# A change to a kernel

A Trainium2 kernel in raw Bass. Each change is traced through the code before it is run; then its result is given, and at the end why.

## The inputs

From the reference program:

~~~python
D_MODEL = 1024
BATCH = 1
SEQ = 512
DEPTH = 1
EPS = 1e-6
N_MOD = 6
CONV_WIDTH = D_MODEL
CONV_KERNEL = 31
MLSTM_HEADS = 4
MLSTM_HEAD_DIM = D_MODEL // MLSTM_HEADS
MLSTM_WIDTH = MLSTM_HEADS * MLSTM_HEAD_DIM
QK_CONV = 4
CHUNK = 64
D_FF = ((8 * D_MODEL + 3 * 256 - 1) // (3 * 256)) * 256
N_GLU = 2 * CONV_WIDTH
N_QK = 2 * MLSTM_WIDTH
N_V = MLSTM_WIDTH
N_O = MLSTM_WIDTH
N_IF = 2 * MLSTM_HEADS
N_MERGE = 2 * D_MODEL
N_IN = N_GLU + N_QK + N_V + N_O + N_IF + N_MERGE
IN_SPLITS = (N_GLU, N_GLU + N_QK, N_GLU + N_QK + N_V, N_GLU + N_QK + N_V + N_O,
             N_GLU + N_QK + N_V + N_O + N_IF)
F_BIAS_OFFSET = N_GLU + N_QK + N_V + N_O + MLSTM_HEADS
PLE_DIM = 256
D_MIX = D_MODEL
RET_HEADS = 4
RET_HEAD_DIM = 128
RET_WIDTH = RET_HEADS * RET_HEAD_DIM
RET_CHUNK = 128
MLA_HEADS = 8
MLA_NOPE_DIM = 64
MLA_ROPE_DIM = 32
MLA_QK_DIM = MLA_NOPE_DIM + MLA_ROPE_DIM
MLA_V_DIM = 64
MLA_WIDTH = MLA_HEADS * MLA_V_DIM
MLA_Q_LORA = 384
MLA_KV_LORA = 256
def setup_inputs(seed=0):
    out = dict(first_inputs(seed))
    for name, value in second_inputs(seed + 1).items():
        if name != "x":
            out[name + "_2"] = value
    return out
def setup_inputs(seed=0):
    import zlib
    import numpy as np
    out = dict(_drawn_inputs(seed))
    spreads = {}
    factors = {'conv_dw_b': 7.233,
     'conv_ln_b': 8.0,
     'b_conv_pw': 8.0,
     'qk_conv_b': 8.0,
     'mlstm_norm_g': 3.301,
     'mla_q_norm_2': 6.58,
     'mla_kv_norm_2': 4.16,
     'ple_norm_2': 3.585,
     'b_ple_gate_2': 8.0,
     'ret_gn_w_2': 8.0}
    for name, (base, spread) in spreads.items():
        noise = np.random.default_rng([zlib.crc32(name.encode()), seed]).standard_normal(out[name].shape)
        drawn = base * np.exp(spread * noise) if base else spread * noise
        out[name] = __import__('jax').numpy.asarray(drawn.astype(out[name].dtype))
    for name, factor in factors.items():
        out[name] = (out[name] * factor).astype(out[name].dtype)
    return out
~~~

## The kernel

This version passes the check below. Parts that the changes do not touch are left out, as marked.

~~~python
from contextlib import ExitStack
import numpy as np
import concourse.bass as bass
from concourse import mybir
ALU = mybir.AluOpType
ACT = mybir.ActivationFunctionType
AX = mybir.AxisListType
F32 = mybir.dt.float32
F32R = mybir.dt.float32r
I32 = mybir.dt.int32
D, S, T = 1024, 512, 4
NF = 2816
NFT = NF // 128
EPS = 1e-6
BIG = 1e30
CHUNK = 8
NRAW, NSPL, NT = 4, 3, 6
VEC = {}
_at = 0
for _name, _n in [("b_ada", 48), ("g_mix", 8), ("b_glu", 16), ("b_qk", 16), ("b_o", 8), ("b_mg", 16),
                  ("b_if", 1), ("dw_b", 8), ("ln_g", 8), ("ln_b", 8), ("b_pw", 8), ("qk_b", 16), ("ml_g", 8),
                  ("g_ffn", 8), ("g_fin", 8), ("g_pre", 8), ("ret_g", 4), ("g_q", 3), ("g_kv", 2), ("g_post", 8),
                  ("g_pf", 8), ("g_pof", 8), ("g_ple", 8), ("b_pg", 8), ("dw_w", 248), ("qk_w", 64)]:
    VEC[_name] = _at
    _at += _n
NVEC = _at
CONST = {"ident": 0, "mbig": 128, "mneg": 256, "invr": 384, "invm": 385, "sgr": 386, "sgm": 387}
NCONST = 388
TWO_PI_1 = 6.28125
TWO_PI_2 = float(np.float32(int((2 * np.pi - TWO_PI_1) * 2 ** 21) / 2 ** 21))
TWO_PI_3 = float(np.float32(2 * np.pi - TWO_PI_1 - TWO_PI_2))
# ... lines 32 to 38 stand in the diff
    def __init__(self, first, n):
        self.free = [(first + i, ()) for i in range(n)]
    def take(self):
        return self.free.pop(0)
    def give(self, i, *labels):
        self.free.append((i, labels))
class Signals:
    def __init__(self, make, known):
        self.make, self.known = make, known
        self.sems, self.count, self.now = {}, {}, {}
    def sem(self, name):
        if name not in self.sems:
            self.sems[name] = self.make(name)
        return self.sems[name]
    def up(self, name, *labels, by=1):
        self.count[name] = self.count.get(name, 0) + by
        for label in labels:
            assert label not in self.now, label
            self.now[label] = (name, self.count[name])
        return self.sem(name), by
    def at(self, *label):
        if not self.known:
            return None
        name, value = self.known[label]
        return self.sem(name), value
class Waited:
    def __init__(self, e, signals):
        self.e, self.had = e, {}
    def wait_ge(self, *pairs):
        for pair in pairs:
            if pair is None:
                continue
            sem, value = pair
            if self.had.get(sem, 0) < value:
                self.had[sem] = value
                self.e.wait_ge(sem, value)
def plan():
    steps = []
    def add(name, *args):
        steps.append((name, args))
    main, misc, tmp = Ring(0, 4), Ring(4, 4), Ring(0, NT)
    small_at, kept = [0], [0]
    def scratch(n):
        if small_at[0] + n > 256:
            small_at[0] = 0
        small_at[0] += n
        return small_at[0] - n
    def keepc(n):
        kept[0] += n
        assert kept[0] <= 176
        return kept[0] - n
    def fence(name):
        add("fence", name)
    units = []
    W = {"cut": 0, "used": 0, "finished": 0, "ahead": 4, "loaded": 0}
    lo_engine = ["dve"]
    def load():
# ... lines 96 to 102 stand in the diff
        was = lo_engine[0]
        lo_engine[0] = eng or was
        while W["cut"] < W["finished"] + W["ahead"] + more:
            split()
        lo_engine[0] = was
    def take(name, tile, first, size):
        units.append((name, tile, first, size))
        W["used"] += 1
        ready()
# ... lines 112 to 128 stand in the diff
            spare.pop(0)()
    def between():
        while later_ops and later_ops[0][0] <= tick[0]:
            later_ops.pop(0)[1]()
        tick[0] += 1
        step(rate[0])
        due[0] += rate[1]
        background(int(due[0]))
        due[0] -= int(due[0])
    tiles = [0]
    def new_tile():
        tiles[0] += 1
        return tiles[0] - 1
    def gemm(src, tile_no, kt, acts, evac):
        b, free = main.take()
        g = new_tile()
        k0 = 0
        while k0 < kt:
            kn = min(CHUNK, kt - k0)
            n = take(src, tile_no, k0 * 128, kn * 128)
            for ka in range(0, kn, 4):
                kb = min(ka + 4, kn)
                add("hl", b, acts, n, ka * 128, k0 + ka, k0 + kb, free)
                if ka == 0:
                    ready(more=1)
                if kb - ka == 4:
                    between()
            last = k0 + kn == kt
            add("lo", b, acts, n, 0, k0, k0 + kn, last, [("unit", n)] + [("tile", g)] * last)
            done()
            k0 += kn
            if k0 < kt:
                between()
        freed = evac(b, g)
        if freed is not None:
            main.give(b, *freed)
        between()
    def small(src, unit, count, kt, acts, evac):
        st = {}
        def tile(c):
            if c == 0:
                st["n"] = take(src, unit, 0, count * kt * 128)
            n = st["n"]
            b, free = main.take()
            g = new_tile()
            add("hl", b, acts, n, c * kt * 128, 0, kt, free)
            if c == count - 1:
                ready(more=1)
            add("lo", b, acts, n, c * kt * 128, 0, kt, True, [("tile", g)] + [("unit", n)] * (c == count - 1))
            if c == count - 1:
                done()
            main.give(b, *evac(unit * count + c, b, g))
            between()
        return [lambda c=c: tile(c) for c in range(count)]
    def gemms(jobs, acts, together=2, hook=None, feed=None):
        group = []
        for src, tile_no, evac, then in jobs[:together]:
            b, free = main.take()
            group.append([b, free, take(src, tile_no, 0, 1024), new_tile(), evac, then])
        for k in range(9):
            if feed:
                feed(k)
            for b, free, n, g, _, _ in group:
# ... lines 192 to 200 left out
        if hook:
            parts = hook()
            next(parts)
            src, tile_no, evac, then = jobs[together]
            held = []
            gemm(src, tile_no, 8, acts, lambda b, g: held.append((b, g)))
            next(parts, None)
            group.append([held[0][0], (), None, held[0][1], evac, then])
        for b, _, _, g, evac, then in group:
            freed = evac(b, g)
            if freed is not None:
                main.give(b, *freed)
# ... lines 213 to 215 left out
        for src, tile_no, evac, then in jobs[len(group):]:
            gemm(src, tile_no, 8, acts, evac)
            if then:
                then()
    def gemm_tok(src, block, kt, acts, evac):
        banks = [main.take() for _ in range(T)]
# ... lines 222 to 233 left out
        for t in range(T):
            main.give(banks[t][0], *evac(t, banks[t][0], g))
        between()
    class SumSq:
# ... lines 238 to 241 left out
        def add(self, src, after, scale=None, eng="dve", last=False):
            if last:
                self.j, free = tmp.take()
                add("square", self.name, self.n, self.j, free, src, after, scale)
            elif self.n == 0:
                add("square", self.name, 0, self.a, self.free, src, after, scale)
                self.t = ("sq", self.name, 0)
            else:
                j, free = tmp.take()
                add("square", self.name, self.n, j, free, src, after, scale)
                add("sum", self.name, self.n, self.a, j, self.t, eng)
                self.t = ("ss", self.name, self.n)
                tmp.give(j, self.t)
            self.n += 1
            return ("sq", self.name, self.n - 1)
        def columns(self):
            b, bfree = misc.take()
# ... lines 259 to 269 left out
    def spread(name, src, after):
        b, bfree = misc.take()
        add("spread", name, src, b, bfree, after)
        return b
    def root_of(ss, width):
        b = ss.columns()
        r = rsqrt(ss.name, ("bank", b), T, 1.0 / width, [("cols", ss.name)])
        misc.give(b, ("rs", ss.name))
        return r
    def rows_of(ss, width):
        return spread(ss.name, ("small", root_of(ss, width)), [("rs", ss.name)])
    def in_turn(n, first, second):
        for i in range(n + 1):
            if i < n:
                first(i)
            if i:
                second(i - 1)
    def normed(name, n, b, after):
        js = [None] * n
        def first(i):
            js[i], free = tmp.take()
            add("norm", name, i, js[i], free, b, after)
        def second(i):
            add("normlo", name, i, js[i])
            tmp.give(js[i], ("hi", name, i), ("lo", name, i))
        in_turn(n, first, second)
        misc.give(b, ("norm", name, n - 1))
    add("begin")
    add("ada_load", 0)
    for _ in range(NRAW):
        load()
    for p in range(1, 4):
        add("ada_load", p)
    gmix = keepc(8)
    ss = SumSq("x0")
    for i in range(8):
        ss.add(("XT", i), [("x", 0, i)])
    add("csil", 0)
    add("mod_dots", 0)
    b0 = rows_of(ss, D)
    low = {}
    def mod_pair(p):
        if p:
            add("mod_dots", p)
        low[p] = [tmp.take() for _ in range(2)]
        for z in range(2):
            add("norm", "n1", 2 * p + z, *low[p][z], b0, [])
    def mod_low(p):
        for z in range(2):
            add("normlo", "n1", 2 * p + z, low[p][z][0])
            tmp.give(low[p][z][0], ("hi", "n1", 2 * p + z), ("lo", "n1", 2 * p + z))
    split()
    split()
    mod_pair(0)
    mod_low(0)
# ... lines 325 to 330 stand in the diff
            if k < 4:
                mod_pair(k // 2 + 2)
            else:
                add("zero_pads")
        if k == 6:
            ready(more=1)
            W["ahead"] = NSPL - 1
            misc.give(b0, ("norm", "n1", 7))
    def ada_more(count):
        for u in ada_left:
            nxt = u + 2 if u < 6 or 22 <= u < 30 else u + 6 if 8 <= u < 18 else None
            if nxt:
                add("ada_more", nxt)
        ada_left.clear()
        for _ in range(count):
            add("ada", ada_at[0])
            ada_left.append(ada_at[0])
            ada_at[0] += 1
    ada_at, ada_left = [0], []
    total = {}
    def conv_sum(i):
        if i == 1:
            total["j"], free = tmp.take()
            add("conv_sum", 1, total["j"], 0, 1, free)
            return
        add("conv_sum", i - 1, total["j"], None, i - 1, ())
        add("conv_sum", i, total["j"], None, i, ())
    def glu(i):
        pending = {}
        def keep(b, g):
            pending["v"] = (b, g)
            return None
        def evac(b, g):
            j, free = tmp.take()
            v, gv = pending["v"]
            add("glu", i, b, g, j, free)
            if i < 7:
                later_ops.append((tick[0] + 1, lambda: product(v, j)))
            else:
                product(v, j)
            tmp.give(j, ("conv_in", i))
            main.give(v, ("conv_in", i))
            return [("glu_gate", i)]
        def product(v, j):
            add("glu_mul", i, v, j)
            if i % 2:
                spare.extend(sums)
                sums.clear()
                if i < 7:
                    sums.append(lambda: conv_sum(i))
                spare.extend([lambda z=z, j=j: add("tap", i - 1 + z, j)
                             for j in range(31) for z in range(2)])
        return [("w_in", i, keep, None), ("w_in", 8 + i, evac, None)]
    sums = []
    rate[:] = [0, 2.4]
    gemms([job for i in range(8) for job in glu(i)], "n1", 4, feed=mod_feed)
    rate[:] = [1, 3.2]
    fence("v")
    add("v_begin")
    for blk in range(2):
        def evac(t, b, g):
            add("v", blk, t, b, g)
            return [("v", blk, t)]
        gemm_tok("w_v", blk, 8, "n1", evac)
    def gates(b, g):
        j, free = tmp.take()
        k, free2 = tmp.take()
        add("gates", b, g, j, free, k, free2)
        forget.extend((j, k))
# ... lines 400 to 405 stand in the diff
        yield
        add("log_forget", *forget)
        for j in forget:
            tmp.give(j, ("lf",))
        k1, free = tmp.take()
        fence("decay")
        add("decay_begin", k1, free, mus)
        for t in range(T):
            add("decay", t, k1, mus)
            yield
        tmp.give(k1, ("decay", 3))
        for k in range(T):
            add("decay_rows", k)
            yield
        for _ in range(5):
            yield
        b, free = misc.take()
        add("decay_cols", b, free, cb, gd)
        misc.give(b, ("cb",), ("gd",))
    side.append(decays())
    fence("qk")
    xp_free = [[("zpad", 1)], [("zpad", 1)]]
    qk_used, held = [[], []], {"scored": 0}
    hm_ready = [False] * 8
    def qk_tile(h, z, i, toks, after):
        def evac(b, g):
            s = z % 2
            j, free = tmp.take()
            add("qk", h, z, i, s, b, g, j, free, xp_free[s])
            xp_free[s] = [("qk_conv", h, z, 3)]
            def silu():
                add("qk_silu", h, z, j, after)
                tmp.give(j, ("qk", h, z))
                toks.append(("qk", h, z))
            later_ops.append((tick[0] + 1, silu))
# ... lines 441 to 458 stand in the diff
            j, freej = tmp.take()
            add("score", h, k, s, b, free, j, freej, jm, jd, cb)
            tmp.give(j, ("sc", h, k))
            misc.give(b, ("sc", h, k))
            if weigh:
                add("weigh", *weigh)
            weigh = (h, k, off, b, j)
# ... lines 466 to 473 stand in the diff
        held["scored"] = h + 1
        for t in range(T):
            b, free = misc.take()
# ... lines 477 to 502 stand in the diff
    def gate_mul(v, i):
        def evac(b, g):
            j, free = tmp.take()
            add("gate_mul", v, i, b, g, j, free)
            tmp.give(j, ("hm", v + 1, i))
            return [("hm_gate", v, i)]
        return evac
    def layer_norm():
# ... lines 511 to 518 stand in the diff
        misc.give(b, ("ln_mean",))
        tmp.give(total["j"], ("ln_mm",))
        ss = SumSq("ln")
        add("ln_sub", 0, i1)
        for z in range(8):
# ... lines 524 to 536 stand in the diff
        fence("ln")
        for z in range(9):
            if z < 8:
                add("ln_out", z, b)
# ... lines 541 to 557 stand in the diff
        def evac(b, g):
            add("gc", i, b, g)
            return [("gc", i)]
        return evac
    rate[:] = [1, 0]
    add("csil", 1)
    add("ada_more", 0)
    add("ada_more", 1)
    for i in range(8):
        gemm("w_in", 40 + i, 8, "n1", gc_evac(i))
        ada_more(1)
    flush()
    fence("pw")
    def pw_evac(i):
        def evac(b, g):
            j, free = tmp.take()
            add("pw", i, b, g, j, free)
            if i < 6:
                ada_more(1)
            add("pw_lo", i, j)
            tmp.give(j, ("hi", "z", i), ("lo", "z", i))
            return [("pw", i)]
        return evac
    for u in range(8, 14):
        add("ada_more", u)
    gemms([("w_pw", i, pw_evac(i), None) for i in range(8)], "a")
    rate[:] = [0, 0]
    ss = SumSq("x1")
    def out_evac(i):
        def evac(b, g):
            add("out", i, b, g)
            ss.add(("XT", i), [("x", 1, i)], last=i == 7)
            return [("x", 1, i)]
        return evac
    gemms([("w_out", i, out_evac(i), lambda: ada_more(2 if ada_at[0] < 24 else 0)) for i in range(8)], "z", 0)
    gffn, gg = keepc(8), keepc(8)
    add("gains", gffn, gg)
    def ffn_up(which, acts, names, hook=None):
        jobs = []
        def part(i):
            pend = {}
            def keep(b, g):
                pend["j"], free = tmp.take()
                add("up_gate", which, i, b, g, pend["j"], free)
                return [("up_gate", which, i)]
            def evac(b, g):
                add("up", which, i, b, g, pend["j"])
                tmp.give(pend["j"], ("hi", f"m{which}", i), ("lo", f"m{which}", i))
                return [("up", which, i)]
            return [(*names(i, 0), keep, None), (*names(i, 1), evac, None)]
        for i in range(NFT):
            jobs += part(i)
        if which == 1:
            jobs = [(*job[:3], lambda: ada_more(1 if ada_at[0] < 32 else 0)) if n % 2 else job
                    for n, job in enumerate(jobs)]
# ... lines 613 to 617 left out
        j, free = tmp.take()
# ... lines 619 to 649 left out
    side.append(rotary())
    rate[0] = 1
    for i in range(8):
        gemm("w_down1", i, NFT, "m1", down_evac(i))
    flush()
    rcol = keepc(4)
    def final_rows():
# ... lines 657 to 659 left out
        misc.give(b1, ("rs", "x2"))
        v, v2 = scratch(4), scratch(4)
        add("fin_cols", r1, v, v2, b2)
        misc.give(b2, ("fin", 1))
# ... lines 664 to 669 left out
        misc.give(b, ("rrow", 1))
        yield
        b = spread("x2", ("small", r1), [("rs", "x2")])
        for i in range(8):
            add("fin_x", i, b)
            if i == 7:
                misc.give(b, ("x", 3, 7))
# ... lines 677 to 682 left out
    side.append(final_rows())
    rate[:] = [1, 0]
# ... lines 685 to 692 left out
    for i in range(3):
        gemm("w_in2", 12 + i, 8, "n3", scaled("CQ", i, ssq))
    for i in range(2):
        gemm("w_in2", 15 + i, 8, "n3", scaled("CKV", i, sskv))
    def rope_rows(name, dst, b, after):
        j, free = tmp.take()
# ... lines 699 to 703 left out
    def kr_evac(b, g):
        freed = rope_rows("kr", ("KR", 0), b, [("tile", g)])
        add("kr_scale")
        return freed
    gemm("w_kr", 0, 8, "n3", kr_evac)
    def rope_full(name, h):
        def evac(b, g):
# ... lines 711 to 715 left out
            return [("turned", name, h, 2)]
        return evac
    def rotated(h):
        gemm("w_in2", h, 8, "n3", rope_full("rq", h))
        gemm("w_in2", 4 + h, 8, "n3", rope_full("rk", h))
# ... lines 721 to 726 left out
    side.append(latent_norm(ssq, 3, "cq"))
    side.append(latent_norm(sskv, 2, "kv"))
    rotated(0)
    flush()
    rate[0] = 0
# ... lines 732 to 750 left out
    def mla_scores(n):
        h, t = divmod(n, T)
        b, free = misc.take()
# ... lines 754 to 756 left out
        misc.give(b, ("mla_exp", h, t))
    def mla_turn(n):
        h, t = divmod(n, T)
        b, free = misc.take()
        add("mla_turn", h, t, b, free, exps[n])
        tmp.give(exps[n], ("mla_tr", h, t))
        misc.give(b, ("mla_pt", h, t))
    def mla_values(n):
        h, t = divmod(n, T)
        if t == 0:
            vbank[h] = main.take()
        add("mla_value", h, t, *vbank[h])
        if t == 3:
            add("mla_out", h, vbank[h][0], rsum, ri)
            main.give(vbank[h][0], ("mo", h))
    ret = {"scored": 0, "done": 0}
    rotated_n = [1]
    def ret_head(h):
        off = 0
        for k in range(T):
            b, free = misc.take()
            add("ret_score", h, k, off, b, free)
            misc.give(b, ("rs_sc", h, k))
# ... lines 780 to 785 left out
        b, free = main.take()
# ... lines 787 to 794 left out
        main.give(b, ("ry", h))
        ret["done"] = h + 1
    def attention():
        current = None
        n = 0
        while n < 37 or ret["done"] < 4:
            if current is None and ret["done"] < 4 and rotated_n[0] > ret["done"]:
                current = ret_head(ret["done"])
            for _ in range(2 if n % 6 == 5 else 1):
# ... lines 804 to 810 left out
            if current is not None and next(current, True):
                current = None
            yield
    side.append(attention())
    rate[0] = 1
    for h in range(1, 4):
        while h > 1 and ret["scored"] < h - 1:
            step()
        rotated(h)
        rotated_n[0] = h + 1
    def rg_evac(i):
        def evac(b, g):
            j, free = tmp.take()
            b2, free2 = misc.take()
            add("rg", i, b, g, j, free, b2, free2)
            misc.give(b2, ("rg", i))
# ... lines 827 to 829 left out
    for i, scored, finished in ((0, 3, 1), (2, 3, 3), (1, 4, 2), (3, 4, 4)):
        while ret["scored"] < scored or ret["done"] < finished:
            step()
        gemm("w_in2", 8 + i, 8, "n3", rg_evac(i))
# ... lines 834 to 836 left out
    for i in range(4):
        b, free = misc.take()
        add("mix_mla", i, b, free)
        misc.give(b, ("lo", "mix", 4 + i))
    rate[0] = 0
# ... lines 842 to 845 left out
            after = ss.add(("bank", b), [("tile", g)], eng="pool", last=i == 7)
# ... lines 847 to 849 left out
    def join_in_turn(name, b, then, later):
        def first(i):
# ... lines 852 to 855 left out
        for i in range(9):
            if i < 8:
                first(i)
# ... lines 859 to 861 left out
        misc.give(b, ("join", name, 7))
    def join(*args):
        for _ in join_in_turn(*args):
# ... lines 865 to 885 left out
    for i in range(5, 8):
        e_products[i]()
        next(joined)
    for _ in joined:
# ... lines 890 to 893 left out
    def ffn_rows():
# ... lines 895 to 898 left out
        misc.give(b, ("rrow", 2))
# ... lines 900 to 902 left out
        misc.give(b, ("rs", "e"))
# ... lines 904 to 906 left out
    for i in range(8):
        gemm("w_down", i, NFT, "m2", branch("FFO", i, ssf))
# ... lines 909 to 911 left out
    def e_rows():
# ... lines 913 to 915 left out
        misc.give(b, ("es", 7))
# ... lines 917 to 925 left out
    return [s for s in steps if s[0] not in ("load", "split") or s[1][0] < len(units)], units
def program(nc, A, out, known):
    steps, units = plan()
    ctx = ExitStack()
    with ctx:
        G = Signals(lambda name: ctx.enter_context(nc.semaphore(name)), known)
        up, at = G.up, G.at
        def each(labels):
            return [at(*label) for label in labels]
# ... lines 935 to 937 left out
        P_ = [ctx.enter_context(nc.psum_tensor(f"bank{i}", [128, 512], F32)) for i in range(8)]
# ... lines 939 to 947 left out
        C_ = place("consts", o, [128, NCONST]); o += (NCONST * 4 + 31) // 32 * 32
# ... lines 949 to 956 left out
        SPH.append(place("sph_first", o, [128, 1024], F32R))
        SPL.append(place("spl_first", o + 4224, [128, 1024], F32R))
        SPH.append(place("sph_second", o - 4224, [128, 1024], F32R))
# ... lines 960 to 962 left out
        TMP = [place(f"tmp{i}", o + 2048 * i, [128, S]) for i in range(NT)]; o += 2048 * NT
# ... lines 964 to 973 left out
        HM = place("hm", B + 66560, [128, 8, S])
        SC = place("sc", B + 82944, [128, 1280])
        SPL.append(place("spl_second", B + 82944, [128, 1024], F32R))
# ... lines 977 to 995 left out
        KR = place("kr", B + 59392, [128, S])
# ... lines 997 to 1022 left out
        HALVES = {"n1": (HH, HL), "z": (HH, HL), "n2": (HH, HL), "n3": (HH, HL), "mix": (HH, HL), "n4": (HH, HL),
# ... lines 1024 to 1049 left out
        lo_of = {n: eng for name, (n, *eng) in ((s, a) for s, a in steps if s == "split") for eng in eng}
# ... lines 1051 to 1067 left out
        def _(e):
            w = Waited(e, G)
            def begin():
# ... lines 1071 to 1077 left out
                e.dma_start(C_[:], A["consts"]).then_inc(*up("d_consts", ("consts",), by=16))
            def load(n):
                name, tile, first, size = units[n]
                if n >= NRAW:
                    w.wait_ge(at("wh", n - NRAW), at("wl", n - NRAW))
                e.dma_start(raw(n), A[name][tile, :, first:first + size]).then_inc(
# ... lines 1084 to 1134 left out
        def _(e):
# ... lines 1136 to 1181 left out
            def spread(name, src, b, bfree, after):
                r = columns_of(src, T)
                w.wait_ge(*each(after), at("consts"), *each(bfree))
# ... lines 1185 to 1187 left out
            def decay_cols(b, free, cb, gd):
                w.wait_ge(at("rowc", 9), at("m_true"), at("consts"), *each(free))
# ... lines 1190 to 1195 left out
            def m_rows(h, b, free, j, freej, jd, freed):
                w.wait_ge(at("decay", 3), at("sel"), *each(free))
                e.matmul(P_[b][:], SEL[:, h, :], MROW[:], start=True, stop=True).then_inc(*up("s_rows", ("m_mm", h)))
# ... lines 1199 to 1258 left out
            run({"hl": hl, "lo": lo, "tok": tok, "columns": columns, "columns_two": columns_two, "spread": spread, "decay_cols": decay_cols, "m_rows": m_rows, "score": score,
# ... lines 1260 to 1263 left out
        def _(e):
            w = Waited(e, G)
            up, fence = follow("ACT")
            def split(n, eng):
# ... lines 1268 to 1271 left out
                if eng == "dma":
# ... lines 1273 to 1316 left out
            def m_rows(h, b, free, j, freej, jd, freed):
                w.wait_ge(at("m_mm", h), *each(freej))
                e.activation(TMP[j][:], P_[b][:], ACT.Copy).then_inc(*up("s_weight", ("m_rows", h)))
            def score(h, k, s, b, free, j, freej, jm, jd, cb):
                w.wait_ge(at("dm", h), at("m_rows", h), at("cb"), *each(freej))
# ... lines 1322 to 1337 left out
            def turn(h, d, b, free):
                w.wait_ge(at("hm_tr", h, d), *fenced("qk"))
                e.activation(HM[:, 2 * h + d, :], P_[b][:], ACT.Copy, scale=vec("ml_g", 2 * h + d)).then_inc(
                    *up("s_head", ("hm", 0, 2 * h + d)))
            def gate_mul(v, i, b, g, j, free):
                w.wait_ge(at("tile", g), *each(free))
                bias = vec("b_mg", 8 + i) if v else vec("b_o", i)
                e.activation(TMP[j][:], P_[b][:], ACT.Sigmoid, bias=bias).then_inc(*up("s_gate", ("hm_gate", v, i)))
# ... lines 1346 to 1359 left out
            def norm(name, i, j, free, b, after):
                w.wait_ge(at("norm", name, i))
                if name in ("n1", "n2"):
# ... lines 1363 to 1457 left out
            run({"split": split, "csil": csil, "square": square, "rsqrt": rsqrt, "glu": glu, "gates": gates, "decay_cols": decay_cols, "qk": qk,
                 "qk_silu": qk_silu, "m_rows": m_rows, "score": score, "vals": vals, "head_scale": head_scale, "turn": turn,
                 "gate_mul": gate_mul, "gc": gc, "ln_mean": ln_mean, "ln_out": ln_out, "pw": pw, "norm": norm,
# ... lines 1461 to 1465 left out
        def _(e):
            w = Waited(e, G)
            up, fence = follow("DVE")
            def split(n, eng):
# ... lines 1470 to 1513 left out
            def conv_sum(i, j, first, z, free):
                a = TMP[j][:]
                w.wait_ge(at("tap", z, 30))
                if first is not None:
                    w.wait_ge(at("tap", 0, 30), *each(free))
                    ins = e.tensor_tensor(a, CO[:, 0, :], CO[:, 1, :], ALU.add)
                else:
                    w.wait_ge(at("conv_sum", z - 1))
                    ins = e.tensor_tensor(a, a, CO[:, z, :], ALU.add)
                ins.then_inc(*up("s_conv", ("conv_sum", z)))
            def v(blk, t, b, g):
                half = slice(blk * 512, (blk + 1) * 512)
                w.wait_ge(at("tile", g), at("vb"), *fenced("v"))
                e.tensor_tensor(VT[:, t, 2 * blk:2 * blk + 2, 0:256], P_[b][:].rearrange("p (a b) -> p a b", a=2),
                                VB[:, half].rearrange("p (a b) -> p a b", a=2), ALU.add).then_inc(
                    *up("s_vtok", ("v", blk, t)))
            def log_forget(j, k):
                p = slice(32, 36)
                w.wait_ge(at("gate", 4), *fenced("v"))
                e.scalar_tensor_tensor(LF[:], TMP[j][p, :], 0.0, TMP[k][p, :], ALU.min, ALU.subtract).then_inc(
                    *up("s_decay", ("lf",)))
            def decay(t, k1, mus):
                q, last = token(t), slice((t + 1) * 128 - 1, (t + 1) * 128)
                m0, m1 = KEEP[0:4, mus + t:mus + t + 1], KEEP[0:4, mus + t + 1:mus + t + 2]
                w.wait_ge(at("gate", 0), at("lf"), at("one_row"), at("mu0"))
                if t:
                    w.wait_ge(at("decay", t - 1))
                e.tensor_tensor_scan(BR[:, q], TMP[k1][0:4, 0:128], LF[:, q], 0.0, ALU.mult, ALU.add).then_inc(
                    *up("s_decay", ("b_row", t)))
                w.wait_ge(at("b_row", t))
                e.tensor_tensor(CR[:, q], IR[:, q], BR[:, q], ALU.subtract).then_inc(*up("s_decay", ("c_row", t)))
                w.wait_ge(at("c_row", t))
                e.tensor_tensor_scan(MROW[:, q], CR[:, q], CR[:, q], m0, ALU.max, ALU.max).then_inc(
                    *up("s_decay", ("m_row", t)))
                w.wait_ge(at("m_row", t))
                e.tensor_tensor(m1, MROW[:, last], BR[:, last], ALU.add).then_inc(*up("s_decay", ("decay", t)))
            def decay_rows(k):
                n = sum(T - i for i in range(k))
                for t in range(k, T):
                    if t == k:
                        w.wait_ge(at("decay", 3))
                        ins = e.tensor_copy(ROWC[:, n, :], CR[:, token(k)])
                    else:
                        w.wait_ge(at("rowc", n - 1))
                        ins = e.tensor_scalar(ROWC[:, n, :], ROWC[:, n - 1, :], BR[:, t * 128 - 1:t * 128], None,
                                              ALU.add)
                    ins.then_inc(*up("s_decay", ("rowc", n)))
                    n += 1
                if k == T - 1:
                    e.tensor_tensor(IR[:], MROW[:], BR[:], ALU.add).then_inc(*up("s_decay", ("m_true",)))
            def decay_cols(b, free, cb, gd):
                w.wait_ge(at("decay_tr"))
                e.tensor_copy(keep(cb, 40), P_[b][:, 0:40]).then_inc(*up("s_decay", ("cb",)))
            def qk(h, z, i, s, b, g, j, free, xp_free):
                for k in range(1, 4):
                    wt = V_[:, VEC["qk_w"] + 4 * i + k:VEC["qk_w"] + 4 * i + k + 1]
                    w.wait_ge(at("qk_conv", h, z, k - 1))
# ... lines 1571 to 1579 stand in the diff
                wide = (T - k) * 128
                w.wait_ge(at("sc_mm", h, k), at("exp", h, k))
                if h:
                    w.wait_ge(at("vals", h - 1, 3))
                e.scalar_tensor_tensor(SC[:, off:off + wide], P_[b][:, 0:wide], 0.0625, TMP[j][:, 0:wide], ALU.mult,
                                       ALU.mult).then_inc(*up("s_head_d", ("sc", h, k)))
            def head_norm(h, cols, gd):
                st, ag, den, r, v2, ww, u = cols
                for t in range(T):
                    w.wait_ge(at("ht", h, t))
                    e.bn_stats(sm(st + 6 * t, 6), HT[:, t, 0:256]).then_inc(*up("s_head_d", ("h_st", h, t)))
                for t in range(T):
                    w.wait_ge(at("h_st", h, t))
                    e.bn_aggr(sm(ag + 2 * t, 2), sm(st + 6 * t, 6)).then_inc(*up("s_head_d", ("h_ag", h, t)))
                var = sm(ag, 8).rearrange("p (t two) -> p t two", two=2)[:, :, 1]
                gcol = keep(gd, 16).rearrange("p (t h) -> p t h", h=4)[:, :, h]
                e.scalar_tensor_tensor(sm(den, 4), HT[:, :, 256], -1.0, HT[:, :, 256], ALU.mult, ALU.max).then_inc(
                    *up("s_head_d", ("h_qn", h)))
                w.wait_ge(at("h_qn", h), at("gd"))
                e.tensor_tensor(sm(den, 4), sm(den, 4), gcol, ALU.max).then_inc(*up("s_head_d", ("h_den", h)))
                w.wait_ge(at("h_den", h))
                e.reciprocal(sm(r, 4), sm(den, 4)).then_inc(*up("s_head_d", ("h_r", h)))
                w.wait_ge(at("h_r", h))
                e.tensor_tensor(sm(v2, 4), sm(r, 4), sm(r, 4), ALU.mult).then_inc(*up("s_head_d", ("h_r2", h)))
                w.wait_ge(at("h_r2", h))
                e.tensor_tensor(sm(ww, 4), sm(v2, 4), var, ALU.mult).then_inc(*up("s_head_d", ("hw", h)))
            def head_scale(h, cols, rr):
                st, ag, den, r, v2, ww, u = cols
                mean = sm(ag, 8).rearrange("p (t two) -> p t two", two=2)[:, :, 0]
                w.wait_ge(at("rs", ("head", h)))
                e.tensor_tensor(sm(u, 4), sm(r, 4), sm(rr, 4), ALU.mult).then_inc(*up("s_head_d", ("h_u", h)))
                w.wait_ge(at("h_u", h))
                e.scalar_tensor_tensor(sm(v2, 4), mean, -1.0, sm(u, 4), ALU.mult, ALU.mult).then_inc(
                    *up("s_head_d", ("h_shift", h)))
            def gate_mul(v, i, b, g, j, free):
                w.wait_ge(at("hm_gate", v, i), at("hm", v, i))
                e.tensor_tensor(HM[:, i, :], HM[:, i, :], TMP[j][:], ALU.mult).then_inc(
                    *up("s_merge", ("hm", v + 1, i)))
            def ln_sub(z, i1):
                w.wait_ge(at("ln_mean"))
                e.tensor_tensor(CO[:, z, :], CO[:, z, :], TMP[i1][:], ALU.subtract).then_inc(
                    *up("s_norm", ("ln_sub", z)))
            def ln_out(z, b):
                w.wait_ge(at("rows", "ln"), at("ln_sub", z))
                e.tensor_tensor(CO[:, z, :], CO[:, z, :], P_[b][:], ALU.mult).then_inc(*up("s_norm", ("ln_mul", z)))
            def ln_cut(z):
                w.wait_ge(at("ln_act", z), *fenced("ln"))
                e.tensor_copy(AH[:, z, :], CO[:, z, :]).then_inc(*up("s_cut", ("hi", "a", z)))
                w.wait_ge(at("hi", "a", z))
                e.tensor_tensor(AL[:, z, :], CO[:, z, :], AH[:, z, :].bitcast(F32), ALU.subtract).then_inc(
                    *up("s_cut", ("lo", "a", z)))
            def pw(i, b, g, j, free):
                w.wait_ge(at("tile", g), at("gc", i), *each(free))
                e.scalar_tensor_tensor(TMP[j][:], P_[b][:], vec("b_pw", i), GC[:, i, :], ALU.add, ALU.mult).then_inc(
                    *up("s_merge", ("pw", i)))
                w.wait_ge(at("pw", i), at("hm", 2, i))
# ... lines 1636 to 1650 left out
            def norm(name, i, j, free, b, after):
                if name == "n1":
# ... lines 1653 to 1666 left out
            def normlo(name, i, j):
                h, low = HALVES[name]
                if i % 2 and name != "n1":
                    return
                w.wait_ge(at("hi", name, i))
                if name in ("n1", "n2"):
# ... lines 1673 to 1700 left out
            def rot_turns(z, m, j, k):
                ang, kk = TRIG[:, 2 * z, :], TMP[j][:]
                by = (2048.0, 1.0)[m]
                if m == 0:
                    w.wait_ge(at("rot_pos"), at("consts"), *fenced("rot"))
# ... lines 1706 to 1714 left out
            def rot_less(z, m, j):
# ... lines 1716 to 1718 left out
                for n, cc in enumerate((TWO_PI_1, TWO_PI_2, TWO_PI_3)):
# ... lines 1720 to 1784 left out
            def rope_full(name, h, b, g, j, free, k, free2):
                w.wait_ge(at("tile", g), at("sin_r"), at("trig_r"), *each(free), *each(free2))
                e.tensor_tensor(TMP[j][:], P_[b][:], COSR, ALU.mult).then_inc(*up("s_rope", ("turned", name, h, 0)))
                e.tensor_tensor(TMP[k][0:64, :], P_[b][64:128, :], SINR[64:128, :], ALU.mult).then_inc(
                    *up("s_rope", ("turned", name, h, 1)))
                e.tensor_tensor(TMP[k][64:128, :], P_[b][0:64, :], SINR[0:64, :], ALU.mult).then_inc(
                    *up("s_rope", ("turned", name, h, 2)))
# ... lines 1792 to 1838 left out
                e.tensor_tensor(TMP[j][:], P_[b][:], RROW[:], ALU.mult).then_inc(*up("s_head_d", ("rg_scaled", i)))
# ... lines 1840 to 1892 left out
            run({"split": split, "sum": total, "rsqrt": rsqrt,
                 "mod_dots": mod_dots, "ada": ada, "glu_mul": glu_mul, "tap": tap, "conv_sum": conv_sum, "v": v, "log_forget": log_forget, "decay": decay,
                 "decay_rows": decay_rows, "decay_cols": decay_cols, "qk": qk, "m_rows": m_rows, "weigh": weigh,
                 "head_norm": head_norm, "head_scale": head_scale, "gate_mul": gate_mul, "ln_sub": ln_sub,
# ... lines 1897 to 1907 left out
        def _(e):
# ... lines 1909 to 1916 left out
            def split(n, eng):
# ... lines 1918 to 1921 left out
                if eng == "dma":
# ... lines 1923 to 1937 left out
            def normlo(name, i, j):
                h, low = HALVES[name]
                if i % 2 == 0 or name == "n1":
# ... lines 1941 to 1949 left out
            def rope_full(name, h, b, g, j, free, k, free2):
                to = (RQ if name == "rq" else RK)[:, h % 2, :]
                w.wait_ge(at("turned", name, h, 2), *fenced("w2"))
# ... lines 1953 to 1965 left out
            run({"begin": begin, "zero_pads": zero_pads, "split": split, "sum": total, "v_begin": v_begin, "decay_begin": decay_begin,
# ... lines 1967 to 1973 left out
def _several(w, c):
    t = _tiles(w)
    n, _, k = t.shape
# ... lines 1977 to 1983 left out
def layout(x):
    f = np.float32
    win, bin_ = x["w_in"][0], x["b_in"][0]
# ... lines 1987 to 1995 left out
    o["w_in"] = _tiles(np.concatenate([win[:, 0:4096], win[:, 5120:6144], win[:, 6152:8200]], axis=1))
# ... lines 1997 to 2033 left out
    cols.append(x["conv_dw_w"][0].reshape(31, 8, 128).transpose(2, 1, 0).reshape(128, 248))
    cols.append(x["qk_conv_w"][0].reshape(4, 16, 128).transpose(2, 1, 0).reshape(128, 64))
# ... lines 2036 to 2047 left out
    o["consts"] = cst
# ... lines 2049 to 2074 left out
~~~

## The check

Each version is built for the chip and then run in the instruction-level simulator with its race detector on. The run must end, and the outputs must be finite and agree with the reference within bounds. A version can fail by a data race, a semaphore race, a deadlock, NaN or inf, wrong values, a read of memory that it has not written, or a refusal by the build. The simulator fills memory that was never written with NaN and refuses most reads of bytes that still belong to an earlier tile.

## Change 1, to the kernel above

~~~diff
--- before.py
+++ after.py
@@ -32,7 +32,13 @@
 MAGIC = 12582912.0
 PI_IN = 3.14159250259
 GMIX, GFFN = 0, 72
-BY_DMA = (5, 25)
+BY_DMA = (*range(6, 25),)
+ATTEND = (3, 2, 0, 7)
+ORDER = [(0, 0), (0, 1), (0, 2), (1, 0), (0, 3), (1, 1), (1, 2), (1, 3)]
+TAPS = [[0, 0, 0, 1], [1, 1, 1, 1], [1, 1, 1, 1], [1, 1, 1, 1], [1.6, 1.6, 1.6, 1.6], [1.6, 1.6, 1.6, 1.6],
+        [1.6, 1.6, 1.6, 1.6], [1.6, 1.6, 1.6, 1.6]]
+LENT = 2
+LNORM = (4, 1, 3, 4, 1, 2)
 SHIFT = {"n1": 0, "n2": 24}
 SCALE = 1.0 / float(np.sqrt(96.0))
 class Ring:
@@ -96,7 +102,7 @@
         add("load", W["loaded"])
         W["loaded"] += 1
     def split():
-        add("split", W["cut"], "dma" if BY_DMA[0] <= W["cut"] < BY_DMA[1] else lo_engine[0])
+        add("split", W["cut"], "dma" if W["cut"] in BY_DMA else lo_engine[0])
         W["cut"] += 1
         load()
     def ready(eng=None, more=0):
@@ -112,17 +118,18 @@
         return W["used"] - 1
     def done():
         W["finished"] += 1
-    side, spare, later_ops = [], [], []
+    side, tail, spare, later_ops = [], [], [], []
     rate, due, tick = [0, 0], [0.0], [0]
     def step(n=1):
         for _ in range(n):
-            while side:
-                if next(side[0], True):
-                    side.pop(0)
-                    continue
-                break
+            for line in (tail, side):
+                while line:
+                    if next(line[0], True):
+                        line.pop(0)
+                        continue
+                    break
     def flush():
-        while side:
+        while side or tail:
             step()
     def background(n):
         for _ in range(min(n, len(spare))):
@@ -325,6 +332,7 @@
     split()
     split()
     mod_pair(1)
+    main.free += [misc.take() for _ in range(LENT)]
     def mod_feed(k):
         if k % 2 == 0 and k < 6:
             mod_low(k // 2 + 1)
@@ -400,6 +408,7 @@
         return [("gate", 0), ("gate", 1)]
     forget = []
     gemm("w_if", 0, 8, "n1", gates)
+    misc.free += [main.take() for _ in range(LENT)]
     cb, gd, mus = keepc(40), keepc(16), keepc(8)
     def decays():
         yield
@@ -441,18 +450,16 @@
             return [("xp", h, z)]
         return evac
     def attend(h, toks):
-        while len(toks) < 4:
-            yield
-        yield
-        yield
-        yield
         s = (h + 1) % 2
         mb, free = misc.take()
         jm, freem = tmp.take()
         jd, freed = tmp.take()
         add("m_rows", h, mb, free, jm, freem, jd, freed)
-        misc.give(mb, ("m_rows", h))
-        yield
+        misc.give(mb, ("m_rows", h), ("dm", h))
+        while len(toks) < 4:
+            yield
+        for _ in range(ATTEND[0]):
+            yield
         off, weigh = 0, None
         for k in range(T):
             b, free = misc.take()
@@ -466,8 +473,8 @@
             off += (T - k) * 128
             yield
         add("weigh", *weigh)
-        yield
-        yield
+        for _ in range(ATTEND[1]):
+            yield
         tmp.give(jm, ("exp", h, 3))
         tmp.give(jd, ("exp", h, 3))
         qk_used[s] = [("sc_mm", h, 3)]
@@ -477,26 +484,28 @@
             add("vals", h, t, b, free)
             misc.give(b, ("ht", h, t))
             yield
+        tail.append(turned(h))
+    def turned(h):
+        for _ in range(ATTEND[2]):
+            yield
         cols = [scratch(24), scratch(8)] + [scratch(4) for _ in range(5)]
         add("head_norm", h, cols, gd)
         r = rsqrt(("head", h), ("small", cols[5]), 4, 1.0, [("hw", h)])
         add("head_scale", h, cols, r)
-        for _ in range(7):
+        for _ in range(ATTEND[3]):
             yield
         for d in range(2):
-            b, free = misc.take()
+            b, free = main.take()
             add("turn", h, d, b, free)
-            misc.give(b, ("hm", 0, 2 * h + d))
+            main.give(b, ("hm", 0, 2 * h + d))
             hm_ready[2 * h + d] = True
-    rate[:] = [1, 0]
-    for h in range(4):
+    def heads(h):
         toks = []
         while h >= 2 and held["scored"] < h - 1:
             step()
         for z in range(4):
             i = 2 * h + z % 2 + (8 if z >= 2 else 0)
-            if h + z >= 3:
-                rate[1] = 1
+            rate[:] = [1, TAPS[h][z]]
             used = qk_used[(h + 1) % 2] + ([("decay_tr",)] if h == 1 else [])
             gemm("w_in", 16 + i, 8, "n1", qk_tile(h, z, i, toks, used))
         side.append(attend(h, toks))
@@ -511,8 +520,8 @@
         while spare:
             yield
         conv_sum(7)
-        yield
-        yield
+        for _ in range(LNORM[5]):
+            yield
         b, free = misc.take()
         i1, free1 = tmp.take()
         add("ln_mean", b, free, i1, free1, total["j"])
@@ -524,13 +533,13 @@
             if z < 7:
                 add("ln_sub", z + 1, i1)
             ss.add(("CO", z), [("ln_sub", z)], last=z == 7)
-            if z % 2:
+            if z % LNORM[1] == LNORM[1] - 1:
                 yield
         tmp.give(i1, ("ln_sub", 7))
-        for _ in range(3):
+        for _ in range(LNORM[2]):
             yield
         r = root_of(ss, D)
-        for _ in range(2):
+        for _ in range(LNORM[3]):
             yield
         b = spread("ln", ("small", r), [("rs", "ln")])
         yield
@@ -541,17 +550,20 @@
             if z:
                 add("ln_cut", z - 1)
             yield
-            if z % 2:
+            if z % LNORM[4] == LNORM[4] - 1:
                 yield
         misc.give(b, ("ln_mul", 7))
-    rate[:] = [1, 1.6]
-    for n, (first, i) in enumerate([(32, i) for i in range(6)] + [(48, i) for i in range(6)] +
-                                   [(32, 6), (32, 7), (48, 6), (48, 7)]):
-        while not hm_ready[i]:
-            step()
-        if n == 9:
+    def gates_on(h):
+        for z in range(4):
+            rate[:] = [1, TAPS[4 + h][z]]
+            i = 2 * h + z % 2
+            while not hm_ready[i]:
+                step()
+            gemm("w_in", (32, 48)[z // 2] + i, 8, "n1", gate_mul(z // 2, i))
+    for work, h in ORDER:
+        (heads, gates_on)[work](h)
+        if (work, h) == ORDER[LNORM[0]]:
             side.append(layer_norm())
-        gemm("w_in", first + i, 8, "n1", gate_mul(0 if first == 32 else 1, i))
     background(1000)
     fence("gc")
     def gc_evac(i):
@@ -1571,9 +1583,9 @@
                     e.scalar_tensor_tensor(TMP[j][:], XP[:, s, k:k + 512], wt, TMP[j][:], ALU.mult, ALU.add).then_inc(
                         *up("s_qk_conv", ("qk_conv", h, z, k)))
             def m_rows(h, b, free, j, freej, jd, freed):
-                w.wait_ge(at("m_rows", h), at("consts"), *each(freed))
+                w.wait_ge(at("m_mm", h), at("consts"), *each(freed))
                 e.tensor_tensor(TMP[jd][:].rearrange("p (t q) -> p t q", t=T),
-                                TMP[j][:].rearrange("p (t q) -> p t q", t=T),
+                                P_[b][:].rearrange("p (t q) -> p t q", t=T),
                                 MBIG.unsqueeze(1).broadcast_to([128, T, 128]), ALU.add).then_inc(
                     *up("s_head_d", ("dm", h)))
             def weigh(h, k, off, b, j):
~~~

### Trace

1. The hunks, in order.
- Constants: `BY_DMA` becomes units 6..24 (was 5..24); new `ATTEND`, `ORDER`, `TAPS`, `LENT`, `LNORM`.
- `split`: membership test; unit 5 moves from "dma" to "dve".
- `step`/`flush`: a second generator line `tail`, advanced before `side`.
- After `mod_pair(1)`: two `misc` PSUM banks move to `main`.
- After the `w_if` gemm: two `main` banks move to `misc`.
- `attend`: `m_rows` is emitted before the `toks` loop; bank `mb` is freed by ("m_rows", h) and ("dm", h).
- `attend`: two yields become `ATTEND[1]` = 2.
- Head tail becomes `turned(h)` on `tail`; `turn` uses `main` banks; the loop becomes `heads(h)` with `TAPS` rates.
- `layer_norm`: yield counts from `LNORM`, three hunks.
- `gates_on(h)` and `ORDER` interleave heads and gate gemms; `layer_norm` is queued after `ORDER[4]` = (0, 3).
- VectorE `m_rows`: waits on ("m_mm", h) instead of ("m_rows", h); reads `P_[b]` instead of `TMP[j]`.

2. Unit 5's split. `lo_engine` starts as "dve", and the `split` step carries the engine as its argument, so the choice follows through. The three `split` bodies are left out. `load(9)` waits on ("wh", 5) and ("wl", 5) by label, whichever engine raises them.

3. Lending banks. `misc` starts as 4,5,6,7. `root_of` takes 4 and gives it back: 5,6,7,4. `spread` takes 5 as `b0`: 6,7,4. The body of `rsqrt` is left out. Two takes move 6 and 7, with their label tuples, so `main` is 0,1,2,3,6,7 and `misc` holds 4. At k == 6 `misc.give(b0, ...)` gives 4,5. `gemms(..., 4)` takes 0..3; later gemms cycle six banks. Does anything need more than two `misc` banks in this window? The printed steps there (`glu`, `conv_sum`, `tap`, `v`, `gates`) take only `tmp` and `main`. On return, `main.take()` yields (bank, labels) pairs, so the next `misc` user waits on `free`. Each ring ends with four banks and no label is dropped.

4. The TensorE side of `m_rows`: `e.matmul(P_[b][:], SEL[:, h, :], MROW[:], start=True, stop=True).then_inc(*up("s_rows", ("m_mm", h)))`. It writes the whole bank, [128, 512] fp32. No other printed line raises "s_rows"; taking only these, ("m_mm", h) is 1,2,3,4 for h = 0..3. It waits on ("decay", 3), emitted by `decays()`, which stands ahead of `attend(0)` in `side`; the earlier emission is therefore still behind it.

5. The ScalarE reader, unchanged: `w.wait_ge(at("m_mm", h), *each(freej))`, then `e.activation(TMP[j][:], P_[b][:], ACT.Copy)`. It reads all 512 columns of bank `mb` on 128 partitions.

6. The VectorE reader, changed: `w.wait_ge(at("m_mm", h), at("consts"), *each(freed))`, then `tensor_tensor` with `P_[b][:]` as first input. Legality: one PSUM tensor input, `MBIG` a broadcast constant waited for through ("consts",), fp32 out to `TMP[jd]` in SBUF, shape [128, 4, 128]. VectorE may take one PSUM input. The bytes are written by the matmul before the read, through ("m_mm", h). Values equal the old ones, since `TMP[j]` was a plain copy. The next writer of the bank waits on both ("m_rows", h) and ("dm", h), which closes the write-after-read.

7. Are the two readers of steps 5 and 6 ordered against each other? Before, VectorE waited on ("m_rows", h) and read SBUF, so ScalarE was alone on the bank. That wait is removed. For h = 0 both engines are released by the same increment of "s_rows". The other waits are ("consts",) on VectorE, and `freej` and `freed`, the labels attached to `jm` and `jd` when they were last given to `tmp`. Those labels belong to steps emitted before this `m_rows`; neither can be ("m_rows", 0) or ("dm", 0), as `jm` and `jd` are given back only later with ("exp", h, 3). Queue position does not help: each engine runs steps in plan order, so everything ahead of VectorE's `m_rows` belongs to earlier steps and cannot wait on ("m_rows", 0), and nothing ahead of ScalarE's copy can wait on ("dm", 0). The first wait that names both labels is ScalarE's `score`, `w.wait_ge(at("dm", h), at("m_rows", h), ...)`, which comes after both reads. The same holds for h = 1, 2, 3. The Trainium skill, "PSUM — Partial Sum Buffer", states that two different engines on one bank and quadrant at once raise a collision error, a ScalarE read against a VectorE read included, and that colliding readers mostly get wrong data. Both reads cover all four quadrants of bank `mb` with no semaphore between them: an unordered bank conflict, first at h = 0.

8. `tmp` pressure. `side` advances only its front generator, so one `attend` holds `jm` and `jd` at a time. `side.append(attend(h, toks))` comes after the four gemms, so the early take does not reach into head h's own gemms; at most the z = 3 `silu` tile is still held. Count during scoring: `total["j"]`, `jm`, `jd`, a `qk` tile until its `silu` fires, and a score tile given back at once: 5, one below `NT`. During `decays`: `total["j"]`, two `forget` tiles, a `qk` tile, then `k1` after the two return. The `layer_norm` overlap depends on `SumSq` and `rsqrt` lines that are left out.

9. `HT` reuse across the split. `turned(h)` is appended after `vals(h, 3)`; the same `step` has already passed `tail`, so on the next step it emits `head_norm` and `head_scale` (`ATTEND[2]` = 0), yields 7 times and emits `turn` on the eighth step after that. `attend(h+1)` starts at the earliest in the step that popped `attend(h)`: 3 yields, 4 score yields, 2 yields, so `vals(h+1, 0)` comes 9 steps after that pop, and `turn(h)` also 9 steps after it, with `tail` advanced first. Emission order `turn(h)` before `vals(h+1, 0)` survives by that margin. The waits inside `vals`, ScalarE's `head_scale` and TensorE's `turn` are left out.

10. `turn` on `main`. It is emitted inside `between()`, while a gemm holds one bank; three are free, and each is returned with ("hm", 0, 2h+d) before the next take. ScalarE is the one printed reader of that bank.

11. `gates_on`. h = 0 gives tiles 32, 33, 48, 49 with (v, i) = (0,0), (0,1), (1,0), (1,1); h = 3 gives 38, 39, 54, 55. v = 0 precedes v = 1 for each i, matching `at("hm", v, i)`. All 16 tiles are covered. `while not hm_ready[i]: step()` advances both lines, and `heads(h)` precedes `gates_on(h)` in `ORDER` with other gemms between them, whose `between()` calls run the last `silu` of head h, so the loop ends.

12. `layer_norm` sits behind `attend(3)` and loops `while spare: yield`. `z % 1 == 0` only adds yields. `background(1000)` drains `spare`, the `gc` gemms step at rate 1, and `flush()` completes the generator before `fence("pw")`. Whether `fence("gc")` covers memory that a late `ln_cut` touches lies in lines left out.

13. Weighing. Steps 2 to 6 and 10 to 11 close on printed lines. Steps 8, 9 and 12 show tight margins but no printed fault, and 9 and 12 come later in the run. Step 7 is structural on every schedule: two engines read one PSUM bank with no order, at head 0. The forecast is that the race detector stops on that bank conflict in `m_rows`; a pass would need read against read to go unreported.

Verdict before the run: it fails with a data race (chance of passing: 14 in 100).

### Result

The version failed with a data race.

~~~text
PsumBankConflict: PSUM bank conflict (core 0): Activation READ(bank5) and the earlier DVE READ(bank5) both use PSUM bank 5, partitions 0-31, and nothing orders them: the earlier instruction is DVE instruction #290 and engine Activation is only synchronized with DVE instructions through #289.
Prior Instruction I-11233 : DVE TensorTensor wait:S[d_consts]>=16 out=[dt.float32@tmp1_81_set:[[512, 128], [1, 512]]] in=[dt.float32@bank5_set:[[512, 128], [1, 512]], dt.float32@consts_64_set+128:[[388, 128], [0, 4], [1, 128]]] op=AluOpType.add  update:S[s_head_d]++1
Current Instruction I-8949 : ACT Activation wait:S[s_qk]>=2 out=[dt.float32@tmp2_82_set:[[512, 128], [1, 512]]] in=[dt.float32@bank5_set:[[512, 128], [1, 512]], 0, 1, 0] func=ActivationFunctionType.Copy  update:S[s_weight]++1
~~~

## Trying a fix

Step 7 found this fault: in `m_rows` for h = 0, DVE's TensorTensor (`s_head_d`) and Activation's Copy (`s_weight`) both read bank5, and Activation is synchronized with DVE only through #289, not #290. The repair tried here orders these two reads; VectorE's changed wait is where that order was lost.

~~~diff
--- before.py
+++ after.py
@@ -1584,5 +1584,5 @@
                         *up("s_qk_conv", ("qk_conv", h, z, k)))
             def m_rows(h, b, free, j, freej, jd, freed):
-                w.wait_ge(at("m_mm", h), at("consts"), *each(freed))
+                w.wait_ge(at("m_rows", h), at("consts"), *each(freed))
                 e.tensor_tensor(TMP[jd][:].rearrange("p (t q) -> p t q", t=T),
                                 P_[b][:].rearrange("p (t q) -> p t q", t=T),
~~~

VectorE now reads the bank only after ScalarE's copy completes, and that copy waited for ("m_mm", h), so the matmul is covered too. VectorE still reads PSUM directly. Both sides run the same step and ScalarE never waits there for ("dm", h), so no cycle arises. Bank release and tile counts are unchanged. The remaining risk is a later fault around `HT`, the `layer_norm` overlap or `fence("gc")`, where lines are left out. Chance of passing: 84 in 100.

The patched version passed the check.

The run confirms that with VectorE behind ("m_rows", h) no bank conflict or other fault is reported; the patched version was not run on a chip. The patch cures the fault and adds only an order that the two reads need. It gives up the overlap of VectorE's add with ScalarE's copy, keeps the PSUM input and the early `m_rows`, and so still needs ("dm", h) in `misc.give`. The printed code shows no second place to mend.

## Why change 1 failed

The deciding rule is in the Trainium skill, "PSUM — Partial Sum Buffer": two engines must not use one bank and quadrant at once, reads against reads included. Before the change, ScalarE's copy was the bank's only printed reader and VectorE took its input from SBUF. By that page a chip raises a collision error and colliding readers mostly get wrong data whenever the two reads overlap in time; not run on a chip.

The trace in hindsight. Step 7 decided it. Its "first at h = 0" agrees with the message, which names no head: the DVE add carries the wait `S[d_consts]>=16`, which `Waited` emits only once on an engine, so it is VectorE's first `m_rows`. Step 9 miscounts: `turned(h)` emits `head_norm` one step after the pop and `turn` seven steps after that, so `turn(h)` comes 8 steps after the pop, not 9, one step ahead of `vals(h+1, 0)`; the order it concluded still holds. Step 10 is too narrow: `step()` also runs in `while not hm_ready[i]: step()` and in the last `between()` of `gemm`, which comes after `main.give`, so `turn` may be emitted while no gemm holds a bank; its conclusion that a bank is free still holds. Step 13 overstates when it says that steps 2 and 3 close on printed lines. Its doubt whether read against read is reported is settled by the message. The doubts of steps 8, 9 and 12 (`tmp` count, `HT` reuse, `fence("gc")`) concern lines that the patched version keeps, and its run reported no fault there; that settles nothing about the chip. Steps 2, 3, 8, 9 and 12 rested on left-out lines (`split` bodies, `rsqrt`, `SumSq`, `vals`, fences).

To carry over. When a change points a VectorE or ScalarE operand straight at a PSUM bank to skip an SBUF copy, list every other engine that still reads or writes the same quadrants of that bank and check that semaphores, directly or through a chain, order those accesses against the new one. A shared wait on the producing matmul orders neither reader against the other.
